# A change to a kernel

A Trainium2 kernel in raw Bass. Each change is traced through the code before it is run; then its result is given, and at the end why.

## The inputs

From the reference program:

~~~python
D_MODEL = 1024
BATCH = 1
SEQ = 256
DEPTH = 2
D_MIX = D_MODEL
CONV_CH = D_MIX // 2
SGU_CH = D_MIX - CONV_CH
CONV_GROUPS = 8
SGU_HEADS = 4
SGU_HEAD_DIM = SGU_CH // SGU_HEADS
CONV_WIDTH = 31
CHUNK = 128
D_IN = 2 * CONV_CH + 2 * SGU_CH
D_FF = 2816
N_EXPERTS = 8
TOP_K = 2
N_DENSE = (DEPTH + 1) // 2
N_MOE = DEPTH // 2
EPS = 1e-6
DEPTH_2 = 1
N_META = 16
BLOCK = 128
PAD = BLOCK - N_META
HEAD_DIM = 64
SB_HEADS = 8
SB_WIDTH = SB_HEADS * HEAD_DIM
SWA_Q_HEADS = 16
SWA_KV_HEADS = 2
SWA_GROUP = SWA_Q_HEADS // SWA_KV_HEADS
SWA_WIDTH = SWA_Q_HEADS * HEAD_DIM
SWA_KV_WIDTH = SWA_KV_HEADS * HEAD_DIM
WINDOW = 128
ROPE_THETA = 10000.0
RMS_EPS = 1e-6
SPLITS = (SB_WIDTH, SB_WIDTH, SB_WIDTH, SWA_WIDTH, SWA_KV_WIDTH, SWA_KV_WIDTH, SB_WIDTH, SWA_WIDTH, D_MODEL, D_MODEL)
IN_COLS = sum(SPLITS)
_drawn_inputs = setup_inputs
def setup_inputs(seed=0):
    out = dict(first_inputs(seed))
    for name, value in second_inputs(seed + 1).items():
        if name != "x":
            out[name + "_2"] = value
    return out
def setup_inputs(seed=0):
    import zlib
    import numpy as np
    out = dict(_drawn_inputs(seed))
    spreads = {}
    factors = {'conv_nb': 3.478,
     'sgu_nb': 3.863,
     'norm_gain_2': 7.977,
     'attn_sinks_2': 8.0,
     'final_norm_gain_2': 2.707}
    for name, (base, spread) in spreads.items():
        noise = np.random.default_rng([zlib.crc32(name.encode()), seed]).standard_normal(out[name].shape)
        drawn = base * np.exp(spread * noise) if base else spread * noise
        out[name] = __import__('jax').numpy.asarray(drawn.astype(out[name].dtype))
    for name, factor in factors.items():
        out[name] = (out[name] * factor).astype(out[name].dtype)
    return out
~~~

## The kernel

This version passes the check below. Parts that the changes do not touch are left out, as marked.

~~~python
import numpy as np
import concourse.bass as bass
from concourse import mybir
F32 = mybir.dt.float32
F32R = mybir.dt.float32r
BF16 = mybir.dt.bfloat16
I32 = mybir.dt.int32
ALU = mybir.AluOpType
ACT = mybir.ActivationFunctionType
AX = mybir.AxisListType
P = 128
T = 256
NB = T // P
D = 1024
KT = D // P
CC = 512
CT = CC // P
ZC = 4 * CC
TAPS = 31
# ... lines 20 to 22 left out
NE = 8
EPS = 1e-6
ITEMS = NE + (2 * T) // (P + 1)
NEG = -1e30
RAWS, SPLITS = 4, 3
RAWSB = 3
SLOT = 3072
MIX_CHUNKS = 12
FFN_CHUNKS = 24
TW = 352
HALF = FF // 2
HT = FT // 2
PIECES = ((0, 512), (512, 1024), (1024, HALF))
LAYER_CHUNKS = MIX_CHUNKS + FFN_CHUNKS
MOE0 = LAYER_CHUNKS + MIX_CHUNKS
SLOTB = 2048
BCH_IN, BCH_SB, BCH_SW, BCH_OUT = 25, 2, 4, 4
META = 16
HD = 64
# ... lines 42 to 48 left out
W2 = 512
TM = T + META
def constants():
    i = np.arange(P)
    ident = np.eye(P)
# ... lines 54 to 65 left out
    before = (i[:, None] < i[None, :]).astype(float)
    e = np.arange(NE)
    earlier = np.tile((e[None, :] < e[:, None]).astype(float).reshape(1, -1), (P, 1))
# ... lines 69 to 75 left out
    half = HD // 2
# ... lines 77 to 89 left out
def model_program(nc, a, out):
# ... lines 91 to 112 left out
    xT_hi, xT_lo = xTm_hi[:, :, 0:T], xTm_lo[:, :, 0:T]
    gain = place("gain", [P, D], F32)
    small = place("small", [P, 2 * P], F32)
    ident, iota = small[:, 0:P], small[:, P:2 * P]
    eps = place("eps", [P, 1], F32)
    sumsq = place("sumsq", [P, NB], F32)
    std = place("std", [P, NB], F32)
# ... lines 120 to 129 left out
    xn = nc.alloc_sbuf_tensor_at("xn", [P, NB, D], F32, offset=R0)
# ... lines 131 to 143 left out
    cols = place("cols", [P, 16 + CT * TAPS], F32, cur)
# ... lines 145 to 189 left out
    before, ones = croute[:, 0:P], croute[:, P:2 * P]
    earlier = croute[:, 2 * P:2 * P + NE * NE].rearrange("p (a b) -> p a b", a=NE)
# ... lines 192 to 209 left out
    which = place("which", [P, 3, NE], F32, cur)
# ... lines 211 to 246 left out
    rden = place("rden", [P, 8, 4], F32, cur)
# ... lines 248 to 257 left out
    ps = nc.alloc_psum_tensor("ps", [P, 8, 512], F32)
# ... lines 259 to 262 left out
    def sem(name):
        return nc.alloc_semaphore(name)
    w_landed = [sem(f"w_landed{s}") for s in range(RAWS)]
    hi_made, lo_made, w_used = sem("hi_made"), sem("lo_made"), sem("w_used")
    wb_landed = [sem(f"wb_landed{s}") for s in range(RAWSB)]
    bhi_made, blo_made, bw_used = sem("bhi_made"), sem("blo_made"), sem("bw_used")
# ... lines 269 to 275 left out
    std_made, rstd_made, xn_made = sem("std_made"), sem("rstd_made"), sem("xn_made")
    xt_filled, xt_hi, xt_lo = sem("xt_filled"), sem("xt_hi"), sem("xt_lo")
    acc_ready, x_made = sem("acc_ready"), sem("x_made")
# ... lines 279 to 294 left out
    ht_filled, ht_hi, ht_lo = sem("ht_filled"), sem("ht_hi"), sem("ht_lo")
    router_hi_made, router_lo_made = sem("router_hi_made"), sem("router_lo_made")
    logits_ready, logit_made, expo_made = sem("logits_ready"), sem("logit_made"), sem("expo_made")
    chosen_made, places_ready, routed = sem("chosen_made"), sem("places_ready"), sem("routed")
    xs_hi, xs_lo = sem("xs_hi"), sem("xs_lo")
    pick_made, rows_made = sem("pick_made"), sem("rows_made")
    g0_filled, g0_hi, g0_freed = sem("g0_filled"), sem("g0_hi"), sem("g0_freed")
# ... lines 302 to 308 stand in the diff
    SOLO_TILE, PE_TILE = 2, 3
    PAIR_STEPS = len(PAIR) * TAPS
    CONV_STEPS = PAIR_STEPS + TAPS + 1
    TILE_FILLS = 6
    GN_BANKS = ((2, 3), (4, 5))
    HC = CC // 2
    GATHER_BANKS = (4, 5, 6, 7)
# ... lines 316 to 321 left out
    def words(c):
        if c >= MOE0:
            j = (c - MOE0) % FFN_CHUNKS
            return 2 * HALF if j < 16 else D * len(half_tiles(j - 16))
# ... lines 326 to 328 left out
        return 8 * TW if j < 16 else D * len(down_tiles(j - 16))
# ... lines 330 to 356 left out
    def chunk(i, j):
        return MOE0 + FFN_CHUNKS * i + j
# ... lines 359 to 365 left out
    def load_item(sp, i, j, src):
        sp.wait_ge(lo_made, chunk(i, j - RAWS + 1))
        rows, width = src.shape[1], src.shape[2]
        sp.dma_start(slot_view(raw, j % RAWS, rows, width), src).then_inc(w_landed[j % RAWS], 16)
    def make_high(act, c):
        act.wait_ge(w_landed[c % RAWS], 16 * (c // RAWS + 1))
        if c >= SPLITS:
            act.wait_ge(w_used, c - SPLITS + 1)
        n = words(c)
        nc.scalar.activation(high[:, c % SPLITS, 0:n], raw[:, c % RAWS, 0:n], ACT.Copy).then_inc(hi_made, 1)
    def make_high_item(act, i, j):
        act.wait_ge(w_landed[j % RAWS], 16 * (MOE0 // RAWS + j // RAWS + 1) + i * (16 * FFN_CHUNKS // RAWS))
        act.wait_ge(w_used, chunk(i, j - SPLITS + 1))
# ... lines 379 to 385 left out
    def make_low_item(dve, i, j):
        dve.wait_ge(hi_made, chunk(i, j + 1))
# ... lines 388 to 390 left out
    def keep_warm(bank, count):
        for _ in range(count):
            nc.tensor.transpose(ps[:, bank, 0:P], ident, ident)
    def three(out, xh, xl, wh, wl, first, last):
        nc.tensor.matmul(out, xh, wh, start=first, stop=False)
        nc.tensor.matmul(out, xh, wl, start=False, stop=False)
        return nc.tensor.matmul(out, xl, wh, start=False, stop=last)
    def row_product(hT, lT, tiles, s, acc_of, blocks, first, last, rings=None, done=None):
        hr, lr = rings or (high, low)
        wh, wl = (slot_view(r, s, len(tiles), D) for r in (hr, lr))
# ... lines 401 to 421 left out
    X_AFTER = {20: (0, 1), 21: (1, 0)}
# ... lines 423 to 432 left out
    mv_filled, mv_read, half_filled, tile_read = sem("mv_filled"), sem("mv_read"), sem("half_filled"), sem("tile_read")
# ... lines 434 to 443 left out
    y_ready, merged_made, x2_made, out_written = sem("y_ready"), sem("merged_made"), sem("x2_made"), sem("out_written")
    upto, minus_ones = csec[:, 0:P], csec[:, P:2 * P]
    CHUNKS2 = BCH_IN + BCH_SB + BCH_SW + BCH_OUT
    def angle(n, which):
        first = 2 * P + 2 * HD * n + HD * which
        return csec[:, first:first + HD]
    V, KV, Q0, Q1, ZB, Z0, Z1, B0, B1, G0, G1 = range(11)
    TILE_CHUNKS = ((0, 1), (6,), (7, 8), (9, 10), (11, 12), (13, 14), (15, 16), (17, 18), (19, 20), (21, 22), (23, 24))
# ... lines 452 to 457 stand in the diff
    PT_BANK, PV_BANK = 6, 7
    SB_OUT = (6, 7, 2, 3)
    SW_OUT = (0, 1, 4, 5)
    def tile_of(c):
        return next(n for n, cs in enumerate(TILE_CHUNKS) if c in cs)
    def input_source(c):
# ... lines 464 to 466 left out
        rows = slice(0, 4 * P) if c == first else slice(4 * P, 8 * P)
        return a["w_in_2"][0, rows, COLUMN[first]:COLUMN[first] + W2].rearrange("(t p) n -> p t n", p=P)
# ... lines 469 to 477 left out
    def second_loads(sp, n_items):
        sp.wait_ge(w_used, chunk(n_items, 0) - 4)
        sp.dma_start(gain_b[:, :], a["norm_gain_2"][0:1, :].to_broadcast([P, D])).then_inc(gain_b_landed, 16)
        for c in range(CHUNKS2):
            if c < 2:
                sp.wait_ge(lo_made, chunk(n_items, 0) - 3 + c)
            elif c >= RAWSB:
                sp.wait_ge(blo_made, c - RAWSB + 1)
            src = input_source(c) if c < BCH_IN else branch_source(c)
            sp.dma_start(slot_view(rawb, c % RAWSB, src.shape[1], src.shape[2]), src).then_inc(wb_landed[c % RAWSB], 16)
        for b in range(NB):
            sp.wait_ge(xn_made, 2 * NORMS - 1 + b)
            sp.dma_start(out[0, b * P:b * P + P, :], xn[:, b, :]).then_inc(out_written, 16)
        sp.wait_ge(out_written, 32)
    def second_small_loads(pool):
# ... lines 493 to 500 left out
        pool.tensor_copy(identb[:, :], ident).then_inc(masks_made, 1)
# ... lines 502 to 509 left out
    def second_scalar(act, n_items, prepare, norm_std, xt_high, finish):
        steps = [0]
        def step(ins):
            steps[0] += 1
            ins.then_inc(act_steps, 1)
            act.wait_ge(act_steps, steps[0])
        def high2(c):
            if c < 2:
                act.wait_ge(lo_made, chunk(n_items, 0) - 1 + c)
            act.wait_ge(wb_landed[c % RAWSB], 16 * (c // RAWSB + 1))
            if c >= SPLITS:
                act.wait_ge(bw_used, c - SPLITS + 1)
            nc.scalar.activation(highb[:, c % SPLITS, :], rawb[:, c % RAWSB, :], ACT.Copy).then_inc(bhi_made, 1)
        def read(n, b, func=ACT.Copy):
# ... lines 524 to 528 left out
            if b == 0 and n != KV:
                act.wait_ge(half_filled, n + 1 - (n > KV))
            else:
                act.wait_ge(bw_used, TILE_CHUNKS[n][-1] + 1)
            nc.scalar.activation(target, ps[:, FILL[b], 0:width], func).then_inc(tile_read, 1)
        def key_tile(t):
            if t < 3:
                act.wait_ge(col_filled, t + 1)
            else:
                act.wait_ge(bw_used, 4)
            nc.scalar.activation(sbkT[:, t, :], ps[:, K_BANKS[t], 0:TM], ACT.Copy).then_inc(kt_made, 1)
        def query_tile(t):
            if t < 3:
                act.wait_ge(col_filled, 3 + t + 1)
            else:
                act.wait_ge(bw_used, 6)
            nc.scalar.activation(sbqT[:, t, :], ps[:, Q_BANKS[t], 0:T], ACT.Copy, scale=HD ** -0.5).then_inc(qt_made, 1)
        def sb_log(p):
# ... lines 547 to 552 left out
            nc.scalar.activation(sb_x[:, u, :, :], sb_x[:, u, :, :], ACT.Ln, bias=one[:, 0:1]).then_inc(sb_log_made, 1)
            nc.scalar.activation(sb_xm[:, u, :], sb_xm[:, u, :], ACT.Ln, bias=one[0:META, 0:1]).then_inc(sb_log_made, 1)
# ... lines 555 to 559 left out
        def query_fill(n):
            act.wait_ge(qk_filled, n + 2)
            nc.scalar.activation(swqT[:, 2 * n:2 * n + 2, :], ps[:, 2 - n % 2, :].rearrange("p (t n) -> p t n", t=2), ACT.Copy,
                                 scale=HD ** -0.5).then_inc(qk_act, 1)
        def sw_exp(h):
# ... lines 565 to 569 left out
            for n in range(4):
                nc.scalar.activation(prob[:, u, n, :], ps[:, s + n % 2, n // 2 * T:n // 2 * T + T], ACT.Exp,
                                     bias=nmax[:, u, n:n + 1], accum_out=den[:, u, n:n + 1]).then_inc(prob_made, 1)
# ... lines 573 to 590 left out
        finish(n_items, last=True)
        high2(2)
        prepare(ACT.Sqrt)
        act.wait_ge(moe_added, 2)
        norm_std(4, 0)
        norm_std(4, 1)
        act.wait_ge(xn_made, 9)
# ... lines 598 to 605 stand in the diff
        read(V, 1)
        high2(5)
        key_tile(0)
        key_tile(1)
        key_tile(2)
        high2(6)
        key_tile(3)
# ... lines 613 to 620 left out
        nc.scalar.activation(meta_v[:, SBW:], ps[0:META, FILL[0], 2 * KVW:4 * KVW], ACT.Copy).then_inc(mv_read, 1)
# ... lines 622 to 673 left out
        nc.scalar.activation(gsig[:, 1, :, 0:W2], gsig[:, 1, :, 0:W2], ACT.Sigmoid).then_inc(gsig_made, 1)
# ... lines 675 to 677 left out
        for c in range(27, 32):
            high2(c)
        high2(32)
        xt_high(5, 0, SB_OUT)
        high2(33)
        xt_high(5, 1, SB_OUT)
        high2(34)
# ... lines 685 to 691 stand in the diff
                dve.wait_ge(w_used, chunk(n_items, 0) - 2 + c)
            dve.wait_ge(bhi_made, c + 1)
            nc.vector.tensor_tensor(lowb[:, c % SPLITS, :], rawb[:, c % RAWSB, :], f(highb[:, c % SPLITS, :]),
                                    ALU.subtract).then_inc(blo_made, 1)
        def rotate(rows, src, heads, n):
            half = HD // 2
            v3 = src.rearrange("p (h d) -> p h d", h=heads)
# ... lines 699 to 717 left out
        def rope_queries(n):
            dve.wait_ge(tile_read, 2 * n + 2)
            for b in range(NB):
                rotate(P, qkv[:, b, W2 * (n - Q0):W2 * (n - Q0) + W2], SWH // 2, b).then_inc(rope_q, 1)
# ... lines 722 to 750 left out
        def sw_den(h):
# ... lines 752 to 754 left out
            nc.vector.reciprocal(rden[:, h, :], rden[:, h, :]).then_inc(den_made, 1)
# ... lines 756 to 760 left out
        def sw_read(h):
# ... lines 762 to 766 left out
            nc.vector.tensor_tensor(qkv[:, b, first:first + 4 * HD].rearrange("p (h d) -> p h d", h=4),
                                    ps[:, PV_BANK, u * 4 * HD:(u + 1) * 4 * HD].rearrange("p (h d) -> p h d", h=4),
                                    rden[:, h, :].rearrange("p (h o) -> p h o", o=1).to_broadcast([P, 4, HD]),
# ... lines 770 to 784 left out
        low2(0)
        low2(1)
        add_last_item()
        nc.vector.memset(one[:, :], 1.0).then_inc(region_free, 1)
        dve.wait_ge(moe_added, 4)
        norm_sum(4)
        norm_apply(4, x, 0)
        norm_apply(4, x, 1)
        dve.wait_ge(xn_made, 10)
# ... lines 794 to 802 stand in the diff
            low2(c)
        sb_m(0)
        rope_keys()
        low2(9)
        sb_m(1)
        low2(10)
        rope_queries(Q0)
        sb_read(0)
        low2(11)
        sb_m(2)
        sb_read(1)
        low2(12)
        rope_queries(Q1)
        low2(13)
        sb_m(3)
        sb_read(2)
        low2(14)
        low2(15)
# ... lines 821 to 823 left out
        low2(16)
        query_fill(3)
        sw_max(0)
        low2(17)
# ... lines 828 to 831 left out
        low2(18)
# ... lines 833 to 835 left out
        low2(19)
        for h in range(1, 6):
# ... lines 838 to 841 left out
            low2(19 + h)
# ... lines 843 to 849 left out
        low2(25)
        sw_read(7)
        sw_gate(1)
        sb_low()
        low2(26)
        sw_low(1)
        low2(27)
        for b in range(NB):
            for half in range(2):
                c = slice(half * 512, half * 512 + 512)
# ... lines 860 to 866 stand in the diff
            g2 = gsig[:, 1, b, c]
            if b == 0:
                dve.wait_ge(y_ready, 1)
            else:
                dve.wait_ge(bw_used, BCH_IN + BCH_SB + BCH_SW)
            dve.wait_ge(gsig_made, 2)
            dve.wait_ge(tile_read, 22)
            step(nc.vector.tensor_tensor(g2, ps[:, SW_OUT[2 * b + half], :], g2, ALU.mult))
# ... lines 875 to 882 stand in the diff
        low2(34)
        def add_last(b):
            for half in range(2):
                part = x[:, b, half * 512:half * 512 + 512]
# ... lines 887 to 899 stand in the diff
        def wide(c, rows=4, width=W2):
            return tuple(slot_view(r, c % SPLITS, rows, width) for r in (highb, lowb))
        def meta_values(c, bank, first, rows, width):
            pe.wait_ge(blo_made, c + 1)
            wh, wl = wide(c, rows, width)
            for k in range(rows):
                kt = 4 * (c % 2) + k if rows == 4 else k
                mm = three(ps[0:META, bank, first:first + width], xTm_hi[:, kt, T:TM], xTm_lo[:, kt, T:TM], wh[:, k, :], wl[:, k, :],
                           kt == 0, kt == KT - 1)
            return mm
        def block(c, b, rows=4, width=W2):
            wh, wl = wide(c, rows, width)
            second_half = c == TILE_CHUNKS[tile_of(c)][-1]
            for k in range(rows):
                kt = 4 * second_half + k if rows == 4 else k
                mm = three(ps[:, FILL[b], 0:width], xT_hi[:, kt, b * P:b * P + P], xT_lo[:, kt, b * P:b * P + P],
                           wh[:, k, :], wl[:, k, :], kt == 0, kt == KT - 1)
            return mm
        def fill(c):
            n = tile_of(c)
            first, last = c == TILE_CHUNKS[n][0], c == TILE_CHUNKS[n][-1]
            pe.wait_ge(blo_made, c + 1)
            for b in range(NB):
                if first:
                    pe.wait_ge(tile_read, 2 * (n - 1) + b + 1)
                    if n == Q0 and b == 0:
                        pe.wait_ge(mv_read, 2)
                mm = block(c, b)
                if last and b == 0:
                    mm.then_inc(half_filled, 1)
            mm.then_inc(bw_used, 1)
        def values():
# ... lines 932 to 946 stand in the diff
            for t in range(4):
                if not c % 2 and banks[t] in FILL:
                    pe.wait_ge(tile_read, FILL.index(banks[t]) + 1)
                for k in range(4):
                    kt = 4 * (c % 2) + k
                    o, cols = ps[:, banks[t], 0:width], slice(t * P, t * P + P)
                    nc.tensor.matmul(o, wh[:, k, cols], xTm_hi[:, kt, 0:width], start=kt == 0, stop=False)
                    nc.tensor.matmul(o, wh[:, k, cols], xTm_lo[:, kt, 0:width], start=False, stop=False)
                    mm = nc.tensor.matmul(o, wl[:, k, cols], xTm_hi[:, kt, 0:width], start=False, stop=kt == KT - 1)
                if c % 2 and t < 3:
                    mm.then_inc(col_filled, 1)
            mm.then_inc(bw_used, 1)
        def keys_values():
            c = TILE_CHUNKS[KV][0]
            pe.wait_ge(blo_made, c + 1)
            pe.wait_ge(qt_made, 1)
            block(c, 0, KT, 2 * KVW)
            meta_values(c, FILL[0], 2 * KVW, KT, 2 * KVW).then_inc(mv_filled, 1)
            pe.wait_ge(qt_made, 2)
            block(c, 1, KT, 2 * KVW).then_inc(bw_used, 1)
# ... lines 967 to 1108 left out
        def branch_block(c, b, tiles, hT, lT, banks, first, last):
            wh, wl = wide(c, 2, D)
            for n, t in enumerate(tiles):
                for half in range(2):
                    cols = slice(half * 512, half * 512 + 512)
                    mm = three(ps[:, banks[2 * b + half], :], hT[:, t, b * P:b * P + P], lT[:, t, b * P:b * P + P],
                               wh[:, n, cols], wl[:, n, cols], first and n == 0, last and n == len(tiles) - 1)
            return mm
        last_item()
        meta_values(0, 3, 0, 4, W2)
        meta_values(1, 3, 0, 4, W2).then_inc(mv_filled, 1)
# ... lines 1120 to 1169 left out
        for n in range(BCH_SB):
            c = BCH_IN + n
            pe.wait_ge(blo_made, c + 1)
            for b in range(NB):
                mm = branch_block(c, b, (2 * n, 2 * n + 1), sbT_hi, sbT_lo, SB_OUT, n == 0, n == BCH_SB - 1)
            mm.then_inc(bw_used, 1)
        pe.wait_ge(ot_lo, 6)
        pe.wait_ge(tile_read, 22)
        for n in range(BCH_SW):
            c = BCH_IN + BCH_SB + n
            pe.wait_ge(blo_made, c + 1)
            for b in range(NB):
                mm = branch_block(c, b, (2 * n, 2 * n + 1), osT_hi, osT_lo, SW_OUT, n == 0, n == BCH_SW - 1)
                if b == 0 and n == BCH_SW - 1:
                    mm.then_inc(y_ready, 1)
            mm.then_inc(bw_used, 1)
        def merged_transposes(b):
            pe.wait_ge(merged_made, 4 + 2 * b + 2)
            for m in range(2):
                for kk in range(4):
# ... lines 1190 to 1211 stand in the diff
    def dense_transposes(pe, j):
        for m in DENSE_AFTER.get(j, ()):
            pe.wait_ge(mult_made, 2 * (-(-(2 * m + 2) * P // TW)))
            if m >= 2:
                pe.wait_ge(ht_lo, m - 1)
            for kk in range(2):
                t = (2 * m + kk) % (4 * TW // P)
                for b in range(NB):
                    mm = nc.tensor.transpose(ps[:, TP[m % 2], (2 * kk + b) * P:(2 * kk + b + 1) * P],
                                             h[:, b, t * P:t * P + P], ident)
            mm.then_inc(ht_filled, 1)
    with nc.Block() as block:
        @block.sync
        def _(sp):
            for b in range(NB):
                sp.dma_start(x[:, b, :], a["x"][0, b * P:b * P + P, :]).then_inc(x_landed[b], 16)
            sp.dma_start(gain[:, :], a["norm_mix"][0:1, :].to_broadcast([P, D])).then_inc(gain_landed[0], 16)
            sp.dma_start(small[:, :], a["c_small"]).then_inc(small_landed, 16)
            c = 0
            for l in range(2):
# ... lines 1232 to 1234 left out
                if l == 0:
                    for j in range(FFN_CHUNKS):
                        load(sp, c, ffn_source(j))
                        c += 1
                        if 4 <= j < 16:
                            zero = a["c_zero"][0:1, :].to_broadcast([P, D])
# ... lines 1241 to 1261 left out
            n_items = sp.value_load(plan[0:1, 3:4], min_val=NE - 1, max_val=ITEMS - 1) + 1
# ... lines 1263 to 1271 left out
        def _(pool):
            def load_gain(n, src):
                pool.wait_ge(xn_made, 2 * n)
                pool.dma_start(gain[:, :], src.to_broadcast([P, D])).then_inc(gain_landed[1], 16)
# ... lines 1276 to 1308 left out
            for r in range(2):
                for b in range(NB):
                    pool.indirect_dma_start(xs, bass.IndirectOffsetOnAxis(row_idx[:, r, b:b + 1], 0), xn[:, b, :],
                                            None).then_inc(xs_landed, 16)
            pool.wait_ge(routed, 1)
            n_items = pool.value_load(plan[0:1, 3:4], min_val=NE - 1, max_val=ITEMS - 1) + 1
            pool.wait_ge(eo_landed, 16 * n_items)
            pool.wait_ge(g0_filled, 5)
            pool.tensor_tensor(turn[:, :], eps[:, :], eps[:, :], ALU.add).then_inc(pool_steps, 1)
# ... lines 1318 to 1321 left out
                                            bass.IndirectOffsetOnAxis(row_idx[:, r, b:b + 1], 0)).then_inc(y_landed, 16)
            pool.wait_ge(y_landed, 16 * 2 * NB)
            for r, y in enumerate((y_first, y_second)):
                for b in range(NB):
                    pool.tensor_scalar(y[:, b, :], y[:, b, :], row_gate[:, r, b:b + 1], None, ALU.mult).then_inc(y_scaled, 1)
            for r, y in enumerate((y_first, y_second)):
                for b in range(NB):
# ... lines 1329 to 1334 stand in the diff
            pool.wait_ge(pool_steps, 2)
            second_small_loads(pool)
            load_gain(5, a["final_norm_gain_2"].rearrange("(o d) -> o d", o=1))
            second_meta_keys(pool)
        @block.scalar
        def _(act):
            made = [0]
# ... lines 1342 to 1346 left out
            def prepare(func):
                tables[0] += 1
                nc.scalar.activation(unused[:, tables[0] - 1:tables[0]], eps[:, :], func)
            def norm_std(n, b):
                if b == 0 or n in (1, 2, 3):
                    if b:
                        act.wait_ge(x_made, 4 * n)
                    nc.scalar.activation(xn[:, b, :], x[:, b, :], ACT.Square, accum_out=sumsq[:, b:b + 1]).then_inc(sumsq_made[b], 1)
                act.wait_ge(sumsq_made[b], n + 1)
                nc.scalar.activation(std[:, b:b + 1], sumsq[:, b:b + 1], ACT.Sqrt, bias=eps[:, 0:1], scale=1.0 / D).then_inc(std_made, 1)
            def xt_high(tn, b, banks=(4, 5, 6, 7)):
                for m in range(2):
                    act.wait_ge(xt_filled, 4 * tn + 2 * b + m + 1)
                    nc.scalar.activation(xT_hi[:, 4 * m:4 * m + 4, b * P:b * P + P],
                                         ps[:, banks[2 * b + m], :].rearrange("p (t n) -> p t n", t=4), ACT.Copy).then_inc(xt_hi, 1)
# ... lines 1362 to 1368 left out
            def mixer(l):
                c0 = LAYER_CHUNKS * l
                def gate(t):
                    if t % 2:
                        act.wait_ge(w_used, c0 + t)
# ... lines 1374 to 1376 left out
                def group_norm(m):
                    pair = slice(2 * m, 2 * m + 2)
# ... lines 1379 to 1382 left out
                    nc.scalar.activation(sq[:, pair, :], ps[:, centred, :].rearrange("p (t n) -> p t n", t=2),
                                         ACT.Square).then_inc(sq_made, 1)
# ... lines 1385 to 1388 left out
                    nc.scalar.activation(std8[:, :], ps[0:8, var, 0:T], ACT.Sqrt, bias=eps[0:8, 0:1]).then_inc(std8_made, 1)
# ... lines 1390 to 1392 left out
                    for t in (2 * m, 2 * m + 1):
                        nc.scalar.activation(sq[:, t, :], yT[:, t, :], ACT.Silu, scale=cols[:, 8 + t:9 + t],
                                             bias=cols[:, 12 + t:13 + t]).then_inc(cs_made, 1)
                    act.wait_ge(cs_made, 4 * l + 2 * m + 2)
                    nc.scalar.activation(xT_hi[:, pair, :], sq[:, pair, :], ACT.Copy).then_inc(cat_hi, 1)
# ... lines 1398 to 1409 left out
                for b in range(NB):
                    if b == 0:
                        act.wait_ge(tile_filled, TILE_FILLS * l + 5)
                    else:
                        act.wait_ge(w_used, c0 + 6)
# ... lines 1415 to 1418 left out
                nc.scalar.activation(vstd[:, :], vmv[:, :, 1], ACT.Sqrt, bias=eps[:, 0:1]).then_inc(vstd_made, 1)
                for n in range(NB * SH):
                    act.wait_ge(vnorm_ready, l + 1)
                    b, hh = n // SH, n % SH
                    part = v[:, b, hh * P:hh * P + P]
                    nc.scalar.activation(part, part, ACT.Identity, bias=vmv[:, n, 0:1], scale=vrstd[:, n:n + 1]).then_inc(vnorm_made, 1)
                high_upto(c0 + 9)
                for b in range(NB):
                    if b == 0:
                        act.wait_ge(tile_filled, TILE_FILLS * l + 6)
                    else:
                        act.wait_ge(w_used, c0 + 8)
# ... lines 1431 to 1434 left out
                nc.scalar.activation(yT[:, PE_TILE, :], ps[:, 6, 0:T], ACT.Identity,
                                     bias=cols[:, 4 + PE_TILE:5 + PE_TILE]).then_inc(y2_made, 1)
# ... lines 1437 to 1443 left out
            act.dma_start(gain_m[:, :], a["norm_gain_2"][0:1, :].to_broadcast([META, D])).then_inc(meta_landed, 16)
# ... lines 1445 to 1450 left out
            nc.scalar.activation(xm_junk[:, :], xm[:, :], ACT.Square, accum_out=meta_s[:, 0:1]).then_inc(meta_sum, 1)
            act.wait_ge(meta_sum, 1)
            nc.scalar.activation(meta_s[:, 1:2], meta_s[:, 0:1], ACT.Sqrt, bias=eps[0:META, 0:1], scale=1.0 / D).then_inc(meta_std, 1)
# ... lines 1454 to 1456 left out
            c0 = MIX_CHUNKS
# ... lines 1458 to 1461 left out
            def dense_silu(q):
                for b in range(NB):
                    act.wait_ge(w_used, MIX_CHUNKS + 2 * q + 1)
# ... lines 1465 to 1483 left out
            def token_high(b):
                act.wait_ge(xn_made, 2 * 3 + b + 1)
                nc.scalar.activation(xn_hi[:, b, :], xn[:, b, :], ACT.Copy).then_inc(xs_hi, 1)
# ... lines 1487 to 1494 left out
            def item(i, mh):
# ... lines 1496 to 1501 left out
                for j in range(3, FFN_CHUNKS + 2):
# ... lines 1503 to 1505 left out
                    if c in (3, 11):
                        half = c // 8
                        act.wait_ge(w_used, chunk(i, c) + 1)
# ... lines 1509 to 1521 left out
                    if c in X_AFTER:
                        part, bank = X_AFTER[c]
                        act.wait_ge(tp_filled, fill_no(i, 6 + part) + 1)
                        nc.scalar.activation(xe_hi[:, 4 * part:4 * part + 4, :],
                                                 ps[:, bank, :].rearrange("p (t n) -> p t n", t=4), ACT.Copy).then_inc(tp_hi, 1)
            def finish(i, last=False):
                act.wait_ge(w_used, chunk(i, 0))
# ... lines 1529 to 1550 left out
            n_items = act.value_load(plan[0:1, 3:4], min_val=NE - 1, max_val=ITEMS - 1) + 1
# ... lines 1552 to 1556 left out
        def _(dve):
# ... lines 1558 to 1563 left out
            def step(ins):
                steps[0] += 1
                ins.then_inc(dve_steps, 1)
                dve.wait_ge(dve_steps, steps[0])
            def norm_sum(n):
                nc.vector.tensor_tensor_reduce(out=xn[:, 1, :], in0=x[:, 1, :], in1=x[:, 1, :], scale=1.0, scalar=0.0,
                                               op0=ALU.mult, op1=ALU.add, accum_out=sumsq[:, 1:2]).then_inc(sumsq_made[1], 1)
            def norm_apply(n, target, b):
                dve.wait_ge(std_made, 2 * n + b + 1)
                nc.vector.reciprocal(rstd[:, b:b + 1], std[:, b:b + 1]).then_inc(rstd_made, 1)
# ... lines 1574 to 1580 left out
            def xt_low(tn, b, banks=(4, 5, 6, 7)):
                for m in range(2):
                    dve.wait_ge(xt_hi, 4 * tn + 2 * b + m + 1)
                    nc.vector.tensor_tensor(xT_lo[:, 4 * m:4 * m + 4, b * P:b * P + P],
                                            ps[:, banks[2 * b + m], :].rearrange("p (t n) -> p t n", t=4),
                                            f(xT_hi[:, 4 * m:4 * m + 4, b * P:b * P + P]), ALU.subtract).then_inc(xt_lo, 1)
            def add_output(n, b):
                for half in range(2):
                    part = x[:, b, half * 512:half * 512 + 512]
                    if b == 0:
                        dve.wait_ge(acc_ready, n + 1)
                    else:
                        dve.wait_ge(w_used, (MIX_CHUNKS, LAYER_CHUNKS, MOE0)[n])
                    nc.vector.tensor_tensor(part, part, ps[:, DOWN[2 * b + half], :], ALU.add).then_inc(x_made, 1)
# ... lines 1595 to 1609 left out
            def token_low(b):
                dve.wait_ge(xs_hi, b + 1)
                nc.vector.tensor_tensor(xn_lo[:, b, :], xn[:, b, :], f(xn_hi[:, b, :]), ALU.subtract).then_inc(xs_lo, 1)
            def mixer(l):
                c0 = LAYER_CHUNKS * l
                base = CONV_STEPS * l
                def gated(t):
                    dve.wait_ge(sig_made, 4 * l + t + 1)
                    if t % 2:
                        dve.wait_ge(w_used, c0 + t + 1)
# ... lines 1620 to 1633 left out
                def solo_taps(first_tap, last_tap):
                    t = SOLO_TILE
                    for k in range(first_tap, last_tap):
                        w, src = cols[:, 16 + TAPS * t + k:17 + TAPS * t + k], cT[:, t, k:k + T]
                        part = (yT if k % 2 == 0 else sq)[:, t, :]
# ... lines 1639 to 1654 left out
                def group_scale(m):
                    pair = slice(2 * m, 2 * m + 2)
# ... lines 1657 to 1660 left out
                def conv_low(m):
                    dve.wait_ge(cat_hi, 4 * l + 3 + m)
                    nc.vector.tensor_tensor(xT_lo[:, 2 * m:2 * m + 2, :], sq[:, 2 * m:2 * m + 2, :],
                                            f(xT_hi[:, 2 * m:2 * m + 2, :]), ALU.subtract).then_inc(cat_lo, 1)
# ... lines 1665 to 1670 left out
                nc.vector.tensor_copy(cols[:, :], ps[:, 6, 0:16 + CT * TAPS]).then_inc(prep_made, 1)
# ... lines 1672 to 1713 left out
                for b in range(NB):
                    dve.wait_ge(sp_filled, 2 * l + b + 1)
                    dve.wait_ge(u_made, 2 * l + b + 1)
                    for hh in range(SH):
                        part = u[:, b, hh * P:hh * P + P]
# ... lines 1719 to 1723 left out
                for m in range(2):
                    dve.wait_ge(cat_hi, 4 * l + m + 1)
                    nc.vector.tensor_tensor(xT_lo[:, 4 + 2 * m:6 + 2 * m, :], ps[:, TP[m], :].rearrange("p (t n) -> p t n", t=2),
                                            f(xT_hi[:, 4 + 2 * m:6 + 2 * m, :]), ALU.subtract).then_inc(cat_lo, 1)
# ... lines 1728 to 1739 left out
            nc.vector.memset(eps[:, :], EPS).then_inc(eps_made, 1)
# ... lines 1741 to 1755 left out
            c0 = MIX_CHUNKS
            for j in range(FFN_CHUNKS):
                low_upto(c0 + min(j + 2, FFN_CHUNKS))
                if j < 16 and j % 2 == 1:
                    q = j // 2
                    for b in range(NB):
                        dve.wait_ge(w_used, MIX_CHUNKS + 2 * q + 2)
                        dve.wait_ge(silu_made, 2 * q + b + 1)
                        part = h[:, b, (q % 4) * TW:(q % 4) * TW + TW]
                        nc.vector.tensor_tensor(part, part, ps[:, 2 + b, 0:TW], ALU.mult).then_inc(mult_made, 1)
# ... lines 1766 to 1804 left out
            def item(i, ml):
# ... lines 1806 to 1809 left out
                for j in range(3, FFN_CHUNKS + 2):
# ... lines 1811 to 1821 left out
                    if c in (7, 15):
                        half = c // 8
                        dve.wait_ge(w_used, chunk(i, c) + 1)
                        for t, (lo, hi) in enumerate(PIECES):
                            dve.wait_ge(esilu_made, 6 * i + 3 * half + t + 1)
                            part = eh[:, half * HALF + lo:half * HALF + hi]
                            nc.vector.tensor_tensor(part, part, ps[:, 3 + t, 0:hi - lo], ALU.mult).then_inc(emult_made, 1)
# ... lines 1829 to 1836 left out
                    if c in X_AFTER:
                        part, bank = X_AFTER[c]
                        dve.wait_ge(tp_hi, fill_no(i, 6 + part) + 1)
# ... lines 1840 to 1878 left out
            for k in range(ITEMS - NE):
                step(nc.vector.scalar_tensor_tensor(which[:, k, :], crowd_at[:, :], float(k), crowd[:, :], ALU.is_equal, ALU.mult))
                step(nc.vector.tensor_tensor_reduce(out=dots[:, k, :], in0=which[:, k, :], in1=number, scale=1.0, scalar=0.0,
                                                    op0=ALU.mult, op1=ALU.add, accum_out=planf[:, k:k + 1]))
# ... lines 1883 to 1890 left out
            n_items = dve.value_load(plan[0:1, 3:4], min_val=NE - 1, max_val=ITEMS - 1) + 1
            with dve.Fori(NE, ITEMS) as i:
                with dve.If(i < n_items):
                    item(i, low_item)
            def add_last_item():
                for half in range(2):
                    c = slice(half * 512, half * 512 + 512)
                    dve.wait_ge(eo_made, 2 * n_items - 1 + half)
                    nc.vector.tensor_tensor(eo_lo[:, c], ps[:, 6 + half, :], f(eo_hi[:, c]), ALU.subtract).then_inc(eo_lo_made, 1)
                for b in range(NB):
                    for half in range(2):
                        part = x[:, b, half * 512:half * 512 + 512]
                        dve.wait_ge(y_added, 2 * NB)
                        dve.wait_ge(last_filled, 2 * b + half + 1)
                        nc.vector.scalar_tensor_tensor(part, ps[:, LAST_BANKS[2 * b + half], :], row_gate[:, 1, b:b + 1], part, ALU.mult,
                                                       ALU.add).then_inc(moe_added, 1)
# ... lines 1907 to 1918 stand in the diff
                    for kk in range(2):
                        for b in range(NB):
                            t = 2 * m + kk
                            mm = nc.tensor.transpose(ps[:, banks[m], (2 * kk + b) * P:(2 * kk + b + 1) * P],
                                                     src[:, b, t * P:t * P + P], ident)
                    mm.then_inc(count, 1)
            def mixer(l):
                c0 = LAYER_CHUNKS * l
                def turned(j):
                    c = c0 + j
                    pe.wait_ge(lo_made, c + 1)
                    wh, wl = (slot_view(r, c % SPLITS, KT, HC) for r in (high, low))
                    for t in range(2):
                        o, chans = ps[:, 2 * (j % 2) + t, 0:T], slice(t * P, t * P + P)
                        for k in range(KT):
                            nc.tensor.matmul(o, wh[:, k, chans], xT_hi[:, k, :], start=k == 0, stop=False)
                            nc.tensor.matmul(o, wh[:, k, chans], xT_lo[:, k, :], start=False, stop=False)
                            mm = nc.tensor.matmul(o, wl[:, k, chans], xT_hi[:, k, :], start=False, stop=k == KT - 1)
                        if t == 0:
                            mm.then_inc(tile_filled, 1)
                    mm.then_inc(w_used, 1)
                def by_token(j):
                    c, kh = c0 + j, j % 2
                    pe.wait_ge(lo_made, c + 1)
                    wh, wl = (slot_view(r, c % SPLITS, 4, CC) for r in (high, low))
# ... lines 1944 to 1950 left out
                    mm.then_inc(w_used, 1)
# ... lines 1952 to 1989 left out
                def out_chunk(n):
# ... lines 1991 to 1993 left out
                    if n == 2:
# ... lines 1995 to 2003 left out
                        mm.then_inc(w_used, 1)
# ... lines 2005 to 2007 left out
                    mm.then_inc(w_used, 1)
# ... lines 2009 to 2012 left out
                pe.wait_ge(xt_lo, 8 * l + 4)
# ... lines 2014 to 2062 left out
            c0 = MIX_CHUNKS
            for j in range(16):
# ... lines 2065 to 2070 left out
                wh, wl = (slot_view(r, c % SPLITS, KT, TW) for r in (high, low))
# ... lines 2072 to 2077 left out
                if j == 0:
                    keep_warm(3, 10)
                    norm_transposes(1, 1, 0)
                    pe.wait_ge(xt_lo, 4 + 2)
# ... lines 2082 to 2085 left out
                    pe.wait_ge(xt_lo, 4 + 4)
# ... lines 2087 to 2090 left out
                mm.then_inc(w_used, 1)
                dense_transposes(pe, j)
            for d in range(6):
# ... lines 2094 to 2099 left out
                row_product(hT_hi, hT_lo, tiles, c % SPLITS, lambda b, half: DOWN[2 * b + half], NB, d == 0,
                            False).then_inc(w_used, 1)
                dense_transposes(pe, 16 + d)
            pe.wait_ge(ht_lo, FT // 2)
            for b in range(NB):
                for d in (6, 7):
                    c = c0 + 16 + d
                    pe.wait_ge(lo_made, c + 1)
                    wh, wl = (slot_view(r, c % SPLITS, len(down_tiles(d)), D) for r in (high, low))
# ... lines 2109 to 2113 left out
                    if b:
                        mm.then_inc(w_used, 1)
                if b == 0:
                    mm.then_inc(acc_ready, 1)
# ... lines 2118 to 2129 left out
            pe.wait_ge(xt_lo, 12 + 2)
# ... lines 2131 to 2134 left out
            pe.wait_ge(xt_lo, 12 + 4)
# ... lines 2136 to 2153 left out
            def token_tiles(i, part, bank):
                pe.wait_ge(xg_landed, 16 * (i + 1))
                pe.wait_ge(tp_freed, fill_no(i, 5 + part))
# ... lines 2157 to 2160 left out
            def item(i):
                first = isinstance(i, int)
                for j in range(16):
                    g, up, half = j // 4, j // 4 % 2, j // 8
                    pe.wait_ge(lo_made, chunk(i, j) + 1)
# ... lines 2166 to 2175 left out
                    wh, wl = (slot_view(r, j % SPLITS, 2, HALF) for r in (high, low))
# ... lines 2177 to 2181 left out
                    mm.then_inc(w_used, 1)
# ... lines 2183 to 2188 left out
                for d in range(8):
                    j = 16 + d
                    tiles = half_tiles(d)
                    pe.wait_ge(lo_made, chunk(i, j) + 1)
                    pe.wait_ge(tp_freed, fill_no(i, max(batch_of(tiles[-1]), 2)) + 1)
                    row_product(eT_hi, eT_lo, tiles, j % SPLITS, lambda b, half: 6 + half, 1, d == 0,
                                d == 7).then_inc(w_used, 1)
# ... lines 2196 to 2219 left out
            n_items = pe.value_load(plan[0:1, 3:4], min_val=NE - 1, max_val=ITEMS - 1) + 1
# ... lines 2221 to 2249 left out
~~~

## The check

Each version is built for the chip and then run in the instruction-level simulator with its race detector on. The run must end, and the outputs must be finite and agree with the reference within bounds. A version can fail by a data race, a semaphore race, a deadlock, NaN or inf, wrong values, a read of memory that it has not written, or a refusal by the build. The simulator fills memory that was never written with NaN and refuses most reads of bytes that still belong to an earlier tile.

## Change 1, to the kernel above

~~~diff
--- before.py
+++ after.py
@@ -302,7 +302,7 @@
     zero_landed, xs_landed, xg_landed = sem("zero_landed"), sem("xs_landed"), sem("xg_landed")
     eo_made, eo_landed, moe_added = sem("eo_made"), sem("eo_landed"), sem("moe_added")
     eo_lo_made, last_filled, y_landed = sem("eo_lo_made"), sem("last_filled"), sem("y_landed")
-    y_scaled, y_added = sem("y_scaled"), sem("y_added")
+    y_scaled, y_added, out_half = sem("y_scaled"), sem("y_added"), sem("out_half")
     tp_filled, tp_hi, tp_freed = sem("tp_filled"), sem("tp_hi"), sem("tp_freed")
     esilu_made, emult_made = sem("esilu_made"), sem("emult_made")
     PAIR = (0, 1)
@@ -452,6 +452,7 @@
     COLUMN = {0: O_SBV, 2: O_SBK, 4: O_SBQ, 6: O_SWK, 7: O_SWQ, 9: O_SWQ + W2, 11: O_SBZ, 13: O_SWZ, 15: O_SWZ + W2,
               17: O_GSB, 19: O_GSB + W2, 21: O_GSW, 23: O_GSW + W2}
     FILL = (4, 5)
+    V_BANKS = (6, 7, 0, 1)
     EXPS = 5
     K_BANKS, Q_BANKS = (0, 1, 2, 3), (4, 5, 6, 7)
     SB_BANK, SB_META = (0, 6), (2, 3)
@@ -598,8 +599,8 @@
         norm_std(5, 0)
         norm_std(5, 1)
         nc.scalar.preload_act_table_set("natural_log_exp_and_others")
-        xt_high(4, 0)
-        xt_high(4, 1)
+        xt_high(4, 0, V_BANKS)
+        xt_high(4, 1, V_BANKS)
         high2(3)
         read(V, 0)
         high2(4)
@@ -685,7 +686,14 @@
         prepare(ACT.Sqrt)
         act.wait_ge(x2_made, 2)
         norm_std(6, 0)
-        norm_std(6, 1)
+        part = rden[:, 0, 0:2]
+        for half in range(2):
+            act.wait_ge(x2_made, 3 + half)
+            step(nc.scalar.activation(xn[:, 1, half * 512:half * 512 + 512], x[:, 1, half * 512:half * 512 + 512], ACT.Square,
+                                      accum_out=part[:, half:half + 1]))
+            if half == 0:
+                step(nc.scalar.activation(sumsq[:, 1:2], part[:, 0:1], ACT.Identity, bias=eps[:, 0:1], scale=1.0 / D))
+        nc.scalar.activation(std[:, 1:2], part[:, 1:2], ACT.Sqrt, bias=sumsq[:, 1:2], scale=1.0 / D).then_inc(std_made, 1)
     def second_vector(dve, n_items, step, norm_sum, norm_apply, xt_low, add_last_item):
         def low2(c):
             if c < 2:
@@ -794,9 +802,9 @@
         norm_sum(5)
         norm_apply(5, xn, 0)
         norm_apply(5, xn, 1)
+        xt_low(4, 0, V_BANKS)
+        xt_low(4, 1, V_BANKS)
         low2(2)
-        xt_low(4, 0)
-        xt_low(4, 1)
         dve.wait_ge(mv_filled, 1)
         nc.vector.tensor_copy(meta_v[:, 0:SBW], ps[0:META, 3, :]).then_inc(mv_read, 1)
         for c in range(3, 9):
@@ -860,7 +868,7 @@
                 dve.wait_ge(bw_used, BCH_IN + BCH_SB)
                 dve.wait_ge(gsig_made, 1)
                 nc.vector.tensor_tensor(merged[:, b, c], ps[:, SB_OUT[2 * b + half], :], gsig[:, 0, b, c], ALU.mult).then_inc(merged_made, 1)
-        for c in range(28, 33):
+        for c in range(28, 32):
             low2(c)
         def add_branch(b, half):
             c = slice(half * 512, half * 512 + 512)
@@ -875,8 +883,9 @@
             nc.vector.tensor_tensor(merged[:, b, c], merged[:, b, c], g2, ALU.add).then_inc(merged_made, 1)
         add_branch(0, 0)
         add_branch(0, 1)
+        low2(32)
+        xt_low(5, 0, SB_OUT)
         add_branch(1, 0)
-        xt_low(5, 0, SB_OUT)
         add_branch(1, 1)
         xt_low(5, 1, SB_OUT)
         low2(33)
@@ -887,13 +896,11 @@
                 if b == 0:
                     dve.wait_ge(acc_ready, 4)
                 else:
-                    dve.wait_ge(bw_used, CHUNKS2)
+                    dve.wait_ge(out_half, half + 1)
                 nc.vector.tensor_tensor(part, part, ps[:, SW_OUT[2 * b + half], :], ALU.add).then_inc(x2_made, 1)
         add_last(0)
         norm_apply(6, xn, 0)
         add_last(1)
-        dve.wait_ge(x2_made, 4)
-        norm_sum(6)
         norm_apply(6, xn, 1)
     def second_tensor(pe, n_items, norm_transposes, last_item):
         mmx = dict(skip_group_check=True)
@@ -932,15 +939,23 @@
             for c in range(2):
                 pe.wait_ge(blo_made, c + 1)
             for b in range(NB):
-                norm_transposes(5, 4, b)
-            for b in range(NB):
-                pe.wait_ge(xt_lo, 16 + 2 * b + 2)
-                for c in range(2):
-                    mm = block(c, b)
-                    if b:
-                        mm.then_inc(bw_used, 1)
-                    elif c:
-                        mm.then_inc(half_filled, 1)
+                norm_transposes(5, 4, b, V_BANKS)
+            o = ps[:, FILL[0], 0:W2]
+            for c in range(2):
+                pe.wait_ge(xt_hi, 16 + c + 1)
+                wh, _ = wide(c)
+                for k in range(4):
+                    nc.tensor.matmul(o, xT_hi[:, 4 * c + k, 0:P], wh[:, k, :], start=c == 0 and k == 0, stop=False)
+            for c in range(2):
+                pe.wait_ge(xt_lo, 16 + c + 1)
+                wh, wl = wide(c)
+                for k in range(4):
+                    nc.tensor.matmul(o, xT_hi[:, 4 * c + k, 0:P], wl[:, k, :], start=False, stop=False)
+                    mm = nc.tensor.matmul(o, xT_lo[:, 4 * c + k, 0:P], wh[:, k, :], start=False, stop=c == 1 and k == 3)
+            mm.then_inc(half_filled, 1)
+            pe.wait_ge(xt_lo, 16 + 4)
+            for c in range(2):
+                block(c, 1).then_inc(bw_used, 1)
         def columns(c, banks, width):
             pe.wait_ge(blo_made, c + 1)
             wh, wl = wide(c)
@@ -1190,22 +1205,55 @@
                     k = 4 * m + kk
                     mm = nc.tensor.transpose(ps[:, SB_OUT[2 * b + m], kk * P:kk * P + P], merged[:, b, k * P:k * P + P], ident)
                 mm.then_inc(xt_filled, 1)
-        keep_warm(SB_OUT[2], 20)
-        for pair in range(2):
-            c0 = CHUNKS2 - BCH_OUT + 2 * pair
-            for b in range(NB):
-                if pair == 0:
-                    merged_transposes(b)
-                    pe.wait_ge(xt_lo, 20 + 2 * b + 2)
+        keep_warm(SB_OUT[2], 10)
+        c0 = CHUNKS2 - BCH_OUT
+        def out_products(c, n, b, half, which):
+            wh, wl = wide(c, 2, D)
+            t = 2 * (c - c0) + n
+            cols = slice(half * 512, half * 512 + 512)
+            xh, xl = xT_hi[:, t, b * P:b * P + P], xT_lo[:, t, b * P:b * P + P]
+            o = ps[:, SW_OUT[2 * b + half], :]
+            if 0 in which:
+                mm = nc.tensor.matmul(o, xh, wh[:, n, cols], start=t == 0, stop=False)
+            if 1 in which:
+                nc.tensor.matmul(o, xh, wl[:, n, cols], start=False, stop=False)
+                mm = nc.tensor.matmul(o, xl, wh[:, n, cols], start=False, stop=t == KT - 1)
+            return mm
+        merged_transposes(0)
+        pe.wait_ge(bhi_made, c0 + 1)
+        pe.wait_ge(xt_hi, 20 + 1)
+        for n in range(2):
+            for half in range(2):
+                out_products(c0, n, 0, half, (0,))
+        pe.wait_ge(blo_made, c0 + 1)
+        pe.wait_ge(xt_lo, 20 + 1)
+        for n in range(2):
+            for half in range(2):
+                out_products(c0, n, 0, half, (1,))
+        pe.wait_ge(blo_made, c0 + 2)
+        for half in range(2):
+            out_products(c0 + 1, 0, 0, half, (0, 1))
+        merged_transposes(1)
+        for half in range(2):
+            out_products(c0 + 1, 1, 0, half, (0, 1))
+        for c in (c0, c0 + 1):
+            pe.wait_ge(xt_lo, 20 + 2 + c - c0 + 1)
+            for n in range(2):
+                for half in range(2):
+                    mm = out_products(c, n, 1, half, (0, 1))
+            mm.then_inc(bw_used, 1)
+        pe.wait_ge(xt_lo, 20 + 2)
+        for c in (c0 + 2, c0 + 3):
+            pe.wait_ge(blo_made, c + 1)
+            for n in range(2):
+                for half in range(2):
+                    mm = out_products(c, n, 0, half, (0, 1))
+        mm.then_inc(acc_ready, 1)
+        for half in range(2):
+            for c in (c0 + 2, c0 + 3):
                 for n in range(2):
-                    c = c0 + n
-                    pe.wait_ge(blo_made, c + 1)
-                    t = 2 * (2 * pair + n)
-                    mm = branch_block(c, b, (t, t + 1), xT_hi, xT_lo, SW_OUT, pair == 0 and n == 0, pair == 1 and n == 1)
-                    if b:
-                        mm.then_inc(bw_used, 1)
-                    elif pair and n:
-                        mm.then_inc(acc_ready, 1)
+                    mm = out_products(c, n, 1, half, (0, 1))
+            mm.then_inc(out_half, 1)
     DENSE_AFTER = {2: (0,), 4: (1,), 6: (2, 3), 8: (4,), 10: (5,), 12: (6, 7), 14: (8,), 16: (9, 10)}
     def dense_free(q):
         return -(-(-(-TW * (q - 3) // P)) // 2)
@@ -1329,6 +1377,7 @@
                     pool.wait_ge(y_scaled, NB * r + b + 1)
                     if r:
                         pool.wait_ge(y_added, b + 1)
+                    pool.wait_ge(w_used, chunk(n_items, 5 + 4 * (NB * r + b) - FFN_CHUNKS))
                     pool.tensor_tensor(x[:, b, :], x[:, b, :], y[:, b, :], ALU.add).then_inc(y_added, 1)
             pool.wait_ge(eo_made, 2 * n_items)
             pool.tensor_tensor(turn[:, :], eps[:, :], eps[:, :], ALU.add).then_inc(pool_steps, 1)
@@ -1907,12 +1956,12 @@
             second_vector(dve, n_items, step, norm_sum, norm_apply, xt_low, add_last_item)
         @block.tensor
         def _(pe):
-            def norm_transposes(n, tn, b):
+            def norm_transposes(n, tn, b, banks=(4, 5, 6, 7)):
                 pe.wait_ge(xn_made, 2 * n + b + 1)
                 for m in range(2):
                     for kk in range(4):
                         k = 4 * m + kk
-                        mm = nc.tensor.transpose(ps[:, 4 + 2 * b + m, kk * P:kk * P + P], xn[:, b, k * P:k * P + P], ident)
+                        mm = nc.tensor.transpose(ps[:, banks[2 * b + m], kk * P:kk * P + P], xn[:, b, k * P:k * P + P], ident)
                     mm.then_inc(xt_filled, 1)
             def token_transposes(src, banks, count):
                 for m in range(2):
~~~

### Trace

1. Hunks in order.
- New semaphore `out_half`, and new tuple `V_BANKS = (6, 7, 0, 1)`.
- ACT: `xt_high(4, b)` reads V_BANKS.
- ACT tail: `norm_std(6, 1)` becomes two half Squares plus Identity plus Sqrt, on `rden[:, 0, 0:2]`, `sumsq[:, 1:2]`, `std[:, 1:2]`, `xn[:, 1]`.
- DVE: `xt_low(4, b)` uses V_BANKS and moves before `low2(2)`. `low2(32)` moves after `add_branch(0, 1)`, and `xt_low(5, 0)` moves before `add_branch(1, 0)`.
- DVE tail: `add_last(1)` waits `out_half`. `x2_made` 4 and `norm_sum(6)` go.
- PE: `values()` is split into high and low products. The output projection is reordered and counts change on `bw_used`, `out_half`.
- Pool: a new wait on `w_used` before each add into x.
- PE: `norm_transposes` takes `banks`.

2. V_BANKS on PE. The transposes wait `xn_made` 11 and 12. DVE makes those after `add_last_item()` and its reads of `6 + half` and LAST_BANKS, and after `std_made` from ACT, which follows `finish`. Are banks 0, 1, 6, 7 still being read then? Every printed DVE and ACT read of them is earlier in its engine's FIFO than the producer of 11. Meta values sit in bank 3, outside V_BANKS. The default tuple equals the old `4 + 2 * b + m`, so other calls keep their banks.

3. Counts in `values()`. `xt_filled` goes 17..20 and ACT makes `xt_hi` 17..20 in the same order. The high loop waits 17 for kt 0..3 (m=0) and 18 for kt 4..7. The low loop waits `xt_lo` 17 and 18. Bank 4 has start once, at c=0, k=0, and stop at c=1, k=3 on the last matmul. Three product kinds over eight kt give all 24 matmuls. `half_filled` gets 1. After `xt_lo` 20, `block(0, 1)` and `block(1, 1)` fill bank 5, and `bw_used` becomes 1 then 2, as `read(V, 1)` expects (1 + 1). Slots 0 and 1 of `highb` and `lowb` are held until then, because `high2(3)` waits `bw_used` 1 and `high2(4)` waits `bw_used` 2.

4. Can the keys overwrite V_BANKS? `columns(2, K_BANKS)` writes banks 0 and 1 after the PE passed `xt_lo` 20, the last DVE read, itself after the ACT reads. Queries in banks 6 and 7 come later still. Bank 3 against the DVE copy of meta values: in both orders the copy follows `low2(2)` and both `xt_low`. The caller between lines 1120 and 1169 is not printed, and the change leaves it alone, so it gives the PE no earlier release for bank 3.

5. Does moving `low2(2)` after `xt_low` make a cycle? `xt_low(4, 0)` needs `xt_hi` 17, hence `xt_filled` 17, hence `blo_made` 2 and `xn_made` 11, all from earlier DVE work. ACT's `high2(3)` needs `bw_used` 1, which needs only `xt_lo` 20. No cycle.

6. DVE order near chunk 32. `low2(28..31)` needs `bhi_made` up to 32. `high2(31)` waits `bw_used` 29, met by chunks 27 and 28. The PE runs chunk 30 with `blo_made` 31 and sets `y_ready` and `bw_used` 31. `add_branch(0, *)` brings `merged_made` to 6. `low2(32)` needs `high2(32)`, which waits `bw_used` 30. `xt_low(5, 0)` needs `xt_filled` 21 and 22 from `merged_transposes(0)`, which waits only `merged_made` 6. That closes without `add_branch(1, *)`.

7. The PE projection has c0 = 31. Banks 0 and 1 are started after `merged_made` 6. Each g2 read of PSUM is a `step`, completed before its merged add, so those reads are over. The first products use t = 0, 1 with `bhi_made` 32 and `xt_hi` 21; the second with `blo_made` 32 and `xt_lo` 21. Chunk 32 gives t = 2 under `blo_made` 33, still m=0. `merged_transposes(1)` waits `merged_made` 8; DVE reaches it since `xt_low(5, 0)` needs no later PE work. Then t = 3. For b=1, waits 23 and 24 cover m=0, banks 4 and 5 are free by `merged_made` 8, and `bw_used` becomes 32 and 33.

8. Is `high2(34)` released correctly? It waits `bw_used` 32, and slot 1 held chunk 31. All chunk 31 products, b=0 included, precede that increment and PE matmuls complete in order. `high2(33)` waits 31, slot 0. `xt_high(5, 1)` sits between them and needs `xt_filled` 24, already available. Chunks 33 and 34 then give t = 4..7 for b=0 and `acc_ready` 4.

9. The final count of `bw_used` is now 33, not 35. Who waits for more? The old `CHUNKS2` wait is replaced, and `high2` needs at most 32. No printed waiter is stranded. `out_half` 1 follows all four t of bank 4, and 2 follows bank 5. DVE waits `half + 1`, so bank 4 is read while the PE writes bank 5: different banks.

10. ACT tail. Squares wait `x2_made` 3 and 4. The accumulator column and `sumsq` are read as pointer or stream inputs by a later ACT op. The Trainium skill's VectorE page warns that a ScalarE accumulator output used as the next scale reads stale without a semaphore. Each producer is a `step`, which waits `act_steps`, so that is covered. Value: s0/D + eps, then sqrt(s1/D + that), correct. `std_made` reaches 14.

11. `rden[:, 0, 0:2]` is written from ACT. DVE's reads of it in `sw_read(0)` precede `x2_made` 3 by the whole branch chain. Does it share bytes with something alive? Its offset is not printed. `merged` and `gsig` are dead by `out_half` 1, because `merged_transposes(1)` and DVE's adds precede it.

12. Removed `x2_made` 4 wait on DVE: `norm_apply(6, xn, 1)` reads x just written by the same engine. Its `std_made` 14 wait comes after ACT passed `x2_made` 4, so the write has completed. ACT's Squares into `xn[:, 1]` are also completed by their steps. The `xn[:, 0]` output DMA is disjoint.

13. Pool waits. `chunk(n_items, 5 - 24)` is the last item's count plus 5, then 9, 13, 17, all below `chunk(n_items, 0)`. Only the PE increments `w_used`. Does the last item need these adds? The printed `y_added` waiters are Pool itself and `add_last_item`, which DVE runs after its item loop and after `low2(1)`. No cycle appears.

14. Nothing fails in the printed lines. The riskiest access is the early start of banks 0 and 1 in the projection, closed by `merged_made` 6 behind the stepped g2 reads. Residual doubt lies in the unprinted placement of `rden`. The forecast is a pass.

Verdict before the run: it passes the check (chance of passing: 87 in 100).

### Result

The version passed the check.

## Why change 1 passed

A near version failed with a data race:

~~~text
PsumBankConflict: PSUM bank conflict (core 0): PE WRITE(ps) and the earlier DVE READ(ps) both use PSUM bank 4, partitions 0-31, and nothing orders them: the earlier instruction is DVE instruction #794 and engine PE is only synchronized with DVE instructions through #793.
Prior Instruction I-3767 : DVE TensorTensor wait:S[xt_hi]>=17 out=[dt.float32r@xTm_lo_57_set:[[2176, 128], [272, 4], [1, 128]]] in=[dt.float32@ps_set+2048:[[4096, 128], [1, 512]], dt.float32@xTm_hi_56_set:[[2176, 128], [272, 4], [1, 128]]] op=AluOpType.subtract  update:S[xt_lo]++1
[cut]
~~~

From that version to this one:

~~~diff
--- before.py
+++ after.py
@@ -453,4 +453,5 @@
               17: O_GSB, 19: O_GSB + W2, 21: O_GSW, 23: O_GSW + W2}
     FILL = (4, 5)
+    V_BANKS = (6, 7, 0, 1)
     EXPS = 5
     K_BANKS, Q_BANKS = (0, 1, 2, 3), (4, 5, 6, 7)
@@ -599,6 +600,6 @@
         norm_std(5, 1)
         nc.scalar.preload_act_table_set("natural_log_exp_and_others")
-        xt_high(4, 0)
-        xt_high(4, 1)
+        xt_high(4, 0, V_BANKS)
+        xt_high(4, 1, V_BANKS)
         high2(3)
         read(V, 0)
@@ -802,6 +803,6 @@
         norm_apply(5, xn, 0)
         norm_apply(5, xn, 1)
-        xt_low(4, 0)
-        xt_low(4, 1)
+        xt_low(4, 0, V_BANKS)
+        xt_low(4, 1, V_BANKS)
         low2(2)
         dve.wait_ge(mv_filled, 1)
@@ -939,5 +940,5 @@
                 pe.wait_ge(blo_made, c + 1)
             for b in range(NB):
-                norm_transposes(5, 4, b)
+                norm_transposes(5, 4, b, V_BANKS)
             o = ps[:, FILL[0], 0:W2]
             for c in range(2):
@@ -1956,10 +1957,10 @@
         @block.tensor
         def _(pe):
-            def norm_transposes(n, tn, b):
+            def norm_transposes(n, tn, b, banks=(4, 5, 6, 7)):
                 pe.wait_ge(xn_made, 2 * n + b + 1)
                 for m in range(2):
                     for kk in range(4):
                         k = 4 * m + kk
-                        mm = nc.tensor.transpose(ps[:, 4 + 2 * b + m, kk * P:kk * P + P], xn[:, b, k * P:k * P + P], ident)
+                        mm = nc.tensor.transpose(ps[:, banks[2 * b + m], kk * P:kk * P + P], xn[:, b, k * P:k * P + P], ident)
                     mm.then_inc(xt_filled, 1)
             def token_transposes(src, banks, count):
~~~

The easiest place to break is the new early product in `values()`. It writes `o = ps[:, FILL[0], 0:W2]`, bank 4, after only `pe.wait_ge(xt_hi, 16 + c + 1)`, which is 17 at c = 0. That wait proves ACT has finished its copy. It does not prove DVE has finished `xt_low`, which reads the same transposes again for the subtraction.

In the near version the transposes sat in `4 + 2 * b + m`, so b = 0, m = 0 was bank 4. The message names that read: a DVE subtract waiting `xt_hi>=17`, input at `ps_set+2048`, and 2048 / 512 = 4. PE was ordered only through DVE #793, not #794. The PE instruction is cut; it is likely the c = 0, k = 0 matmul.

Here `V_BANKS = (6, 7, 0, 1)` moves the transposes and both their readers off bank 4. Bank 5 is written only after `pe.wait_ge(xt_lo, 16 + 4)`. Banks 0 and 1 return to use in the key columns after that same wait.

The deciding rule, two engines on one bank and quadrant must be ordered, comes from the message. The Trainium skill's PSUM page states it for the chip too, for reads and writes.

The trace in hindsight. The forecast was right, but the deciding risk was closed only by implication. Step 2 checked whether banks 0, 1, 6 and 7 were free for the transposes. Step 3 recounted the bank 4 group and its `xt_hi` waits. Neither asked who else reads bank 4 when only `xt_hi` 17 has been reached, and step 14 named the projection's banks 0 and 1 as riskiest.

Recounted: 8 + 16 = 24 matmuls, final `bw_used` 33, `std_made` 14, Pool offsets 5, 9, 13, 17.

Steps 2 (LAST_BANKS), 4 (bank 3 release) and 11 (`rden` placement) rested on left-out lines. The pass settles these doubts for the checker only.

To carry over. When a matmul is started on an earlier semaphore because it needs only the high part, check every remaining reader of its destination PSUM bank, especially the engine that rereads the transposes to form the low part.
